# A change to a kernel

A Trainium2 kernel in Tile. Each change is traced through the code before it is run; then its result is given, and at the end why.

## The inputs

From the reference program:

~~~python
D_MODEL = 2048
BATCH = 1
SEQ = 256
DEPTH = 2
DEC_BATCH = 8
DEC_SEQ = 16
PAST_LEN = 128
CHUNK = 64
Q_BLOCK = 64
HEAD_DIM = 128
ATT_WIDTH = D_MODEL // 2
CONV_WIDTH = D_MODEL // 4
POOL_WIDTH = D_MODEL // 4
N_HEADS = ATT_WIDTH // HEAD_DIM
N_KV_HEADS = 2
KV_WIDTH = N_KV_HEADS * HEAD_DIM
N_IDX_HEADS = 16
IDX_DIM = 64
TOPK_MAX = 256
ROPE_THETA = 10000.0
CONV_K = 31
POOL_WINDOWS = (2, 4, 8, 16)
N_POOL_GROUPS = 4
POOL_GROUP = POOL_WIDTH // N_POOL_GROUPS
POOL_HIST = 15
PLE_DIM = 256
EPS = 1e-6
_SPLITS = (("q", ATT_WIDTH), ("k", KV_WIDTH), ("v", KV_WIDTH), ("qi", N_IDX_HEADS * IDX_DIM),
           ("ki", IDX_DIM), ("wi", N_IDX_HEADS), ("g_att", ATT_WIDTH), ("glu", 2 * CONV_WIDTH),
           ("g_conv", CONV_WIDTH), ("pool_in", POOL_WIDTH), ("g_pool", POOL_WIDTH))
N_IN = 2 * ATT_WIDTH + 2 * KV_WIDTH + N_IDX_HEADS * IDX_DIM + IDX_DIM + N_IDX_HEADS + 3 * CONV_WIDTH + 2 * POOL_WIDTH
kernel_name = "hybrid_stream_dsa_conv_pool"
def setup_inputs(seed: int = 0) -> dict:
    key = jax.random.key(seed)
    ks = jax.random.split(key, 24)
    nrm = lambda k, shape, s: jax.random.normal(k, shape, jnp.float32) * s
    return {
        "x_prompt": nrm(ks[0], (BATCH, SEQ, D_MODEL), 1.0),
        "x_sample": nrm(ks[1], (DEC_BATCH, DEC_SEQ, D_MODEL), 1.0),
        "p_prompt": nrm(ks[2], (DEPTH, BATCH, SEQ, PLE_DIM), 1.0),
        "p_sample": nrm(ks[3], (DEPTH, DEC_BATCH, DEC_SEQ, PLE_DIM), 1.0),
        "cache_k": nrm(ks[4], (DEPTH, DEC_BATCH, PAST_LEN, N_KV_HEADS, HEAD_DIM), 1.0),
        "cache_v": nrm(ks[5], (DEPTH, DEC_BATCH, PAST_LEN, N_KV_HEADS, HEAD_DIM), 1.0),
        "cache_kidx": nrm(ks[6], (DEPTH, DEC_BATCH, PAST_LEN, IDX_DIM), 1.0),
        "state_conv": nrm(ks[7], (DEPTH, DEC_BATCH, CONV_K - 1, CONV_WIDTH), 0.5),
        "state_pool": nrm(ks[8], (DEPTH, DEC_BATCH, POOL_HIST, POOL_WIDTH), 1.0),
        "norm_mix": 1.0 + nrm(ks[9], (DEPTH, D_MODEL), 0.05),
        "w_in": nrm(ks[10], (DEPTH, D_MODEL, N_IN), D_MODEL ** -0.5),
        "conv_w": nrm(ks[11], (DEPTH, CONV_K, CONV_WIDTH), CONV_K ** -0.5),
        "conv_b": nrm(ks[12], (DEPTH, CONV_WIDTH), 0.02),
        "conv_ln_g": 1.0 + nrm(ks[13], (DEPTH, CONV_WIDTH), 0.05),
        "conv_ln_b": nrm(ks[14], (DEPTH, CONV_WIDTH), 0.02),
        "conv_pw": nrm(ks[15], (DEPTH, CONV_WIDTH, CONV_WIDTH), CONV_WIDTH ** -0.5),
        "pool_w": nrm(ks[16], (DEPTH, N_POOL_GROUPS, POOL_GROUP, POOL_GROUP), POOL_GROUP ** -0.5),
        "pool_scale": 1.0 + nrm(ks[17], (DEPTH, POOL_WIDTH), 0.1),
        "w_out": nrm(ks[18], (DEPTH, D_MODEL, D_MODEL), D_MODEL ** -0.5),
        "norm_ple": 1.0 + nrm(ks[19], (DEPTH, D_MODEL), 0.05),
        "w_ple_gate": nrm(ks[20], (DEPTH, D_MODEL, D_MODEL), D_MODEL ** -0.5),
        "w_ple_proj": nrm(ks[21], (DEPTH, PLE_DIM, D_MODEL), PLE_DIM ** -0.5),
        "norm_final": 1.0 + nrm(ks[22], (D_MODEL,), 0.05),
    }
def setup_inputs(seed=0):
    import zlib
    import numpy as np
    out = dict(_drawn_inputs(seed))
    spreads = {}
    factors = {'conv_b': 4.811, 'conv_ln_g': 3.655, 'conv_ln_b': 8.0, 'norm_ple': 3.759}
    for name, (base, spread) in spreads.items():
        noise = np.random.default_rng([zlib.crc32(name.encode()), seed]).standard_normal(out[name].shape)
        drawn = base * np.exp(spread * noise) if base else spread * noise
        out[name] = __import__('jax').numpy.asarray(drawn.astype(out[name].dtype))
    for name, factor in factors.items():
        out[name] = (out[name] * factor).astype(out[name].dtype)
    return out
~~~

## The kernel

This version passes the check below. Parts that the changes do not touch are left out, as marked.

~~~python
from collections import deque
from contextlib import ExitStack
import concourse.bass as bass
import concourse.tile as tile
from concourse import mybir
from concourse._compat import with_exitstack
F32 = mybir.dt.float32
F32R = mybir.dt.float32r
BF16 = mybir.dt.bfloat16
AF = mybir.ActivationFunctionType
OP = mybir.AluOpType
AX = mybir.AxisListType.X
DEPTH = 2
D = 2048
KD = 16
TP = 256
NB = 8
TS = 16
N = TP + NB * TS
PAST = 128
KS = PAST + TS
EPS = 1e-6
CK = 31
WINDOWS = (2, 4, 8, 16)
HIST = 15
NEG = -3.0e38
# ... lines 27 to 40 stand in the diff
    nc = tc.nc
    V, A, G, T, S = nc.vector, nc.scalar, nc.gpsimd, nc.tensor, nc.sync
    const = ctx.enter_context(tc.tile_pool(name="const", bufs=1))
    wpool = ctx.enter_context(tc.tile_pool(name="w", bufs=1))
    act = ctx.enter_context(tc.tile_pool(name="act", bufs=1))
    psum = ctx.enter_context(tc.tile_pool(name="ps", bufs=1, space=bass.MemoryType.PSUM))
    dram = ctx.enter_context(tc.tile_pool(name="dr", bufs=1, space=bass.MemoryType.DRAM))
    pieces = []
    def add_piece(src, n):
        pieces.append((src, n))
    for i in range(4):
        add_piece(I["wpp"][0, i], 8)
    for l in range(DEPTH):
        at = 0
        for n, (kind, _) in enumerate(ORDER):
            if n == POOL_AT:
                add_piece(I["poolw"][l], 4)
            if n == CONV_AT:
                add_piece(I["convpw"][l, 0], 8)
                add_piece(I["convpw"][l, 1], 8)
            for _ in range(4 if kind == "v" else 2):
                add_piece(I["win"][l, at], 8)
                at += 1
        for i in range(32):
            add_piece(I["wout"][l, i], 8)
        for m in range(KD):
            if l > 0 and m % 4 == 0:
                add_piece(I["wpp"][l, m // 4], 8)
            add_piece(I["wple"][l, 2 * m], 8)
            add_piece(I["wple"][l, 2 * m + 1], 8)
    W = {}
# ... lines 72 to 78 stand in the diff
            src, n = pieces[i]
            r = wpool.tile([128, 8 * 128], F32, name="wraw", tag="wraw", bufs=RAWS)
            S.dma_start(out=r[:, :n * 128], in_=src)
            raw[i] = r
            st["dma"] += 1
    def w_split(upto):
        while st["split"] < min(upto, len(pieces)):
            i = st["split"]
            w_dma(i + 1)
            n = pieces[i][1] * 128
            r = raw.pop(i)
# ... lines 90 to 96 stand in the diff
        i = st["use"]
        st["use"] += 1
        w_split(i + 1)
        return W.pop(i)
    def w_ahead():
# ... lines 102 to 116 stand in the diff
        return vecs[:, l * 184 + off: l * 184 + off + n]
    NM, NP, CB, LG, LB, PS, CW, NF = 0, 16, 32, 36, 40, 44, 48, 172
    def tmp(shape=(128, N), name="t", bufs=6, dt=F32):
        return act.tile(list(shape), dt, name=name, tag="tmp" if name == "t" else name, bufs=bufs)
    def bank(tag):
        return psum.tile([128, 512], F32, name=tag, tag=tag, bufs=4)
    def stats(sumsq, n, out):
        ps = bank("sd")
        for i in range(3):
            T.matmul(ps[:, i:i + 1], sumsq.t[:, 128 * i:128 * i + 128], ones[:, 0:1], start=True, stop=True)
# ... lines 127 to 138 left out
        ps = bank("sd")
        for i in range(3):
            T.transpose(ps[:, 128 * i:128 * i + 128], y[:, i:i + 1].to_broadcast([128, 128]), ident)
        rb = act.tile([128, N], F32, name="rb", tag="rb", bufs=2)
        V.tensor_copy(rb, ps[:, :N])
        out["col"] = y
        out["rb"] = rb
    def split_scaled(x, g, hi, lo):
        A.activation(hi, x, AF.Copy, scale=g)
        V.scalar_tensor_tensor(lo, x, g, hi.bitcast(F32), OP.mult, OP.subtract)
    def split(x, hi, lo):
        A.activation(hi, x, AF.Copy)
        V.tensor_tensor(lo, x, hi.bitcast(F32), OP.subtract)
    class SumSq:
# ... lines 153 to 159 stand in the diff
            else:
# ... lines 161 to 167 stand in the diff
        def __init__(self, gen):
            self.g = gen
            self.done = False
        def step(self):
# ... lines 172 to 191 left out
        T.matmul(ps, hi_w, hx, start=first, stop=False)
        T.matmul(ps, hi_w, lx, start=False, stop=False)
        T.matmul(ps, lo_w, hx, start=False, stop=last)
    def mstep(xs, evac, gate):
        ps = bank("mm")
        for h in range(2):
            w_ahead()
            hi, lo = w_next()
            for j in range(8):
                k = 8 * h + j
                mm3(ps[:, :N], hi[:, 128 * j:128 * j + 128], lo[:, 128 * j:128 * j + 128], xs[k][0], xs[k][1],
                    k == 0, k == KD - 1)
# ... lines 204 to 206 left out
        pending.append(lambda: evac(ps))
    def ple_proj(i, phi, plo, put):
        w_ahead()
        hi, lo = w_next()
        for j in range(4):
            ps = bank("sd")
            for k in range(2):
                c = slice(256 * j + 128 * k, 256 * j + 128 * k + 128)
# ... lines 215 to 221 stand in the diff
        S.dma_start(out=t, in_=I["pT"][0, :, k])
        praw.append(t)
# ... lines 224 to 230 stand in the diff
        split(praw[k], phi[k], plo[k])
    xs, xt = [], []
    ss = SumSq()
    def x_in(k):
        x = buf("B", "hl"[k // 8], k % 8, f"x{k}", F32)
        S.dma_start(out=x, in_=I["xT"][k])
        xt.append(x)
    def x_split(k):
        hi = buf("A", "h", k, f"xh0_{k}")
        lo = buf("A", "l", k, f"xl0_{k}")
        split_scaled(xt[k], vec(0, NM + k), hi, lo)
        xs.append((hi, lo))
    x_dram = dram.tile([KD, 128, N], F32, name="x_dram")
    pp_dram = dram.tile([KD, 128, N], F32, name="pp_dram")
    def pp_out(m, ps):
        t = tmp()
        if m % 2:
            A.activation(t, ps[:, :N], AF.Copy)
        else:
            V.tensor_copy(t, ps[:, :N])
        S.dma_start(out=pp_dram[m], in_=t)
    for i in range(4):
        ple_proj(i, phi, plo, pp_out)
        for k in range(4 * i, 4 * i + 4):
# ... lines 255 to 270 stand in the diff
    for l in range(DEPTH):
        last = l == DEPTH - 1
        cur, oth = ("A", "B") if l % 2 == 0 else ("B", "A")
        flags = set()
        R = {}
        with ExitStack() as mixctx:
            mix = mixctx.enter_context(tc.tile_pool(name=f"mix{l}", bufs=1))
            def mt(shape, tag, bufs=1, dt=F32, name=None):
                return mix.tile(list(shape), dt, name=name or tag, tag=tag, bufs=bufs)
            tabs = {}
            def load_tab(i):
                tabs[i] = mt([128, 2, N], "tab", name=f"tab{i}")
# ... lines 283 to 289 stand in the diff
                S.dma_start(out=t, in_=I["selh"])
                A.activation(selh, t, AF.Copy)
            kiAB = mt([128, 2, N], "kipt", name="kiAB")
            G.memset(kiAB, 0.0)
            kT = [mt([128, N], f"kT{g}") for g in range(2)]
            Vt = mt([128, 3, 256], "Vt")
            qi = [buf(oth, "h", 8 + t, f"qi{l}_{t}", F32) for t in range(8)]
            qis = mt([128, NB, 8, TS], "qis", name="qis")
            qas = mt([128, NB, 8, TS], "qas")
            q = [buf(oth, "l", 8 + h, f"q{l}_{h}", F32) for h in range(8)]
            cacc = [None] * 4
            po = [None] * 4
            cat = {}
# ... lines 303 to 316 stand in the diff
            wi_s = mt([128, 2, NB], "wi_s")
            def ev_t0(ps):
                scale_tab(0)
                cosI, sinI = tabs[0][:, 0], tabs[0][:, 1]
                V.scalar_tensor_tensor(wiT, ps[96:112, :N], 1.0 / 32, R["rb"][96:112], OP.mult, OP.mult)
# ... lines 322 to 329 stand in the diff
                S.dma_start(out=O["kidx"][l, 0:32], in_=kiAB[0:32, 0, :])
                S.dma_start(out=O["kidx"][l, 32:64], in_=kiAB[64:96, 0, :])
                flags.add("t0")
            def ev_qi(t):
                def f(ps):
                    rope(ps, tabs[0][:, 0], tabs[0][:, 1], qi[t], qis[:, :, t, :])
                    if t == 7:
                        flags.add("qi")
                        load_tab(1)
                        scale_tab(1)
                return f
            def ev_k(g):
                def f(ps):
                    rope(ps, tabs[1][:, 0], tabs[1][:, 1], kT[g])
                    S.dma_start(out=O["k"][l, g], in_=kT[g])
                return f
            def ev_q(h):
                def f(ps):
                    rope(ps, tabs[1][:, 0], tabs[1][:, 1], q[h], qas[:, :, h, :])
                    flags.add(f"q{h}")
                return f
            u_t = {}
            def ev_gb(m):
                def f(ps):
                    t = tmp()
                    V.tensor_tensor(t, ps[:, :N], R["rb"], OP.mult)
                    th = mt([128, N], "gth", name="gth")
                    A.activation(th, t, AF.Tanh, scale=0.5)
                    R["gth"] = th
                return f
# ... lines 360 to 368 stand in the diff
                    t = tmp()
# ... lines 370 to 381 stand in the diff
                for m in range(4):
                    while f"ga{m}" not in flags:
                        yield
# ... lines 385 to 416 stand in the diff
                yield
                ln = {}
                yield from stats(ss, 512, ln)
# ... lines 420 to 423 left out
                for m in range(4):
                    d = tmp()
                    V.tensor_tensor(d, cacc[m], ln["rb"], OP.mult)
                    y = mt([128, N], "lnt", bufs=3)
                    A.activation(y, d, AF.Identity, bias=vec(l, LB + m), scale=vec(l, LG + m))
                    th = tmp()
                    A.activation(th, y, AF.Tanh, scale=0.5)
                    sv = mt([128, N], "lnt", bufs=3)
                    V.scalar_tensor_tensor(sv, th, 1.0, y, OP.add, OP.mult)
                    hi = buf(oth, "h", 4 + m, f"yh{l}_{m}")
                    lo = buf(oth, "h", 8 + m, f"yl{l}_{m}")
                    split(sv, hi, lo)
                    ys.append((hi, lo))
                    yield
                R["ys"] = ys
                flags.add("convy")
# ... lines 440 to 446 stand in the diff
            def ev_pi(g):
                def f(ps):
                    w = WINDOWS[g]
                    u = p_t[g]
                    us = u[:, HIST + TP:].rearrange("p (b j) -> p b j", b=NB)
                    rbs = R["rb"][:, TP:].rearrange("p (b j) -> p b j", b=NB)
                    V.tensor_tensor(u[:, HIST:HIST + TP], ps[:, :TP], R["rb"][:, :TP], OP.mult)
                    V.tensor_tensor(us[:, :, HIST:], ps[:, TP:N].rearrange("p (b j) -> p b j", b=NB), rbs, OP.mult)
                    S.dma_start(out=O["poolp"][l, g], in_=u[:, TP:TP + HIST])
                    S.dma_start(out=O["pools"][l, g], in_=u[:, HIST + TP:])
                    src = u
# ... lines 458 to 468 stand in the diff
                    ssv = src[:, HIST + TP:].rearrange("p (b j) -> p b j", b=NB)
                    V.tensor_tensor(r[:, :w - 1], src[:, HIST:HIST + w - 1], invc[:, :w - 1], OP.mult)
                    V.tensor_tensor(r[:, :w - 1], r[:, :w - 1], u[:, HIST:HIST + w - 1], OP.subtract)
                    V.scalar_tensor_tensor(r[:, w - 1:TP], src[:, HIST + w - 1:HIST + TP], 1.0 / w,
                                           u[:, HIST + w - 1:HIST + TP], OP.mult, OP.subtract)
                    V.scalar_tensor_tensor(r[:, TP:].rearrange("p (b j) -> p b j", b=NB), ssv[:, :, HIST:], 1.0 / w,
                                           us[:, :, HIST:], OP.mult, OP.subtract)
                    hi = buf(oth, "h", g, f"rh{l}_{g}")
                    lo = buf(oth, "l", g, f"rl{l}_{g}")
                    split(r, hi, lo)
                    r_t[g] = (hi, lo)
                return f
            def gate_out(ps, k, src, mul, half=False):
                g = tmp()
                V.scalar_tensor_tensor(g, ps[:, :N], 0.5, R["rb"], OP.mult, OP.mult)
                th = tmp()
# ... lines 485 to 488 left out
                V.scalar_tensor_tensor(c, src, mul, sg, OP.mult, OP.mult)
                hi = buf(oth, "h", k, f"ch{l}_{k}")
                A.activation(hi, c, AF.Copy)
                lo = buf(oth, "l", k, f"cl{l}_{k}")
                V.tensor_tensor(lo, c, hi.bitcast(F32), OP.subtract)
                cat[k] = (hi, lo)
            def ev_gp(g):
                return lambda ps: gate_out(ps, g, po[g], vec(l, PS + g))
            def ev_gc(m):
                return lambda ps: gate_out(ps, 4 + m, R["oc"][m], 0.5)
            def ev_gt(h):
# ... lines 500 to 506 stand in the diff
            masks = mt([128, KS], "masks", dt=BF16)
            def topk(work, n):
                v8 = mt([128, 8], "v8", bufs=2)
                for i in range(0, n, 8):
                    V.max(v8, work)
                    if n - i < 8:
                        V.memset(v8[:, n - i:], TAKEN)
                    V.match_replace(out=work, in_to_replace=v8, in_values=work, imm_value=TAKEN)
                    if i + 8 < n:
# ... lines 516 to 521 stand in the diff
                ps = bank("sd")
# ... lines 523 to 534 stand in the diff
                    yield
                for qt in range(2):
                    nk = 128 * (qt + 1)
                    acc = mt([128, TP], "sc", bufs=2)[:, :nk]
                    for t in range(8):
                        ps = bank("sd")
                        T.matmul(ps[:, :2 * nk].rearrange("p (a k) -> p a k", a=2),
                                 qi[t][:, 128 * qt:128 * qt + 128], kiAB[:, :, :nk], start=True, stop=True)
                        rl = mt([128, 512], "rp", bufs=2, name="rl")
                        A.activation(rl[:, :2 * nk], ps[:, :2 * nk], AF.Relu)
                        for j in range(2):
                            w = wi_tok[:, qt, 2 * t + j:2 * t + j + 1]
                            if t == 0 and j == 0:
                                V.tensor_scalar(acc, rl[:, :nk], w, None, OP.mult)
                            else:
                                V.scalar_tensor_tensor(acc, rl[:, j * nk:j * nk + nk], w, acc, OP.mult, OP.add)
                        yield
                    V.memset(acc[0:64, nk - 64:nk], NEG)
                    yield from topk(acc, 64)
                    V.tensor_scalar(maskp[qt], acc, TAKEN, OFF, OP.not_equal, OP.mult)
                    yield
                scp = bank("sd")
# ... lines 557 to 563 stand in the diff
                             stop=(b == NB - 1))
                kb = load_ki(0)
                yield
                before = None
                for b in range(NB):
                    nxt = load_ki(b + 1) if b + 1 < NB else None
                    ps = bank("sd")
                    T.matmul(ps[:, :2 * KS].rearrange("p (a k) -> p a k", a=2), qis[:, b].rearrange("p t j -> p (t j)"), kb,
                             start=True, stop=True)
                    if before is not None:
                        add_s(b - 1, before)
                    rl = mt([128, 512], "rp", bufs=2, name="rls")
# ... lines 576 to 582 stand in the diff
                flags.add("idx")
                sc = mt([128, TP], "sc", bufs=2)[:, :KS]
                V.tensor_copy(sc, scp[:, :KS])
                yield from topk(sc, KS // 4)
                V.tensor_scalar(masks, sc, TAKEN, OFF, OP.not_equal, OP.mult)
                def soft_p(qt, hp):
                    nk = 128 * (qt + 1)
                    g = hp // 2
                    ps = bank("sd")
                    for i in range(2):
# ... lines 593 to 600 stand in the diff
                    for i in range(2):
                        A.activation(p[:, i * nk:i * nk + nk], ps[:, i * nk:i * nk + nk], AF.Exp,
                                     bias=mx[:, i:i + 1], scale=SCALE, accum_out=sm[:, i:i + 1])
                    V.reciprocal(sm, sm)
                    for i in range(2):
                        V.tensor_scalar(p[:, i * nk:i * nk + nk], p[:, i * nk:i * nk + nk], sm[:, i:i + 1], None, OP.mult)
# ... lines 607 to 622 left out
                for g in range(2):
                    while f"q{4 * g + 3}" not in flags:
                        yield
                    for qt in range(2):
                        pt = mt([128, 2, 4, 128], "kipt", name="pt")
# ... lines 628 to 634 left out
                    yield
                def load_s(b):
                    c0 = TP + TS * b
# ... lines 638 to 644 stand in the diff
                    S.dma_start(out=vb, in_=I["cv"][l, b])
                    vn = vbn[0:TS, b % 2, 256:512]
                    S.dma_start(out=vn, in_=Vt[TS * b:TS * b + TS, 2, :])
                    return vb, vn
                def soft_s(b, kb):
                    ps = bank("sd")
                    T.matmul(ps[:, :KS], selh[:, b, :], masks, start=True, stop=False, skip_group_check=True)
# ... lines 652 to 659 stand in the diff
                    A.activation(p, ps[:, :KS], AF.Exp, bias=mx, scale=SCALE, accum_out=sm)
                    V.reciprocal(sm, sm)
                    V.tensor_scalar(p, p, sm, None, OP.mult)
                    return p
                def trans_s(p):
                    ps = bank("sd")
                    T.transpose(ps[:, 0:128], p[:, 0:128], ident)
                    T.transpose(ps[0:TS, 128:256], p[:, 128:KS], ident)
                    t = tmp()
                    pa, pn = t[:, 0:128], t[0:TS, 128:256]
                    A.activation(pa, ps[:, 0:128], AF.Copy)
                    A.activation(pn, ps[0:TS, 128:256], AF.Copy)
# ... lines 672 to 693 left out
            def v_step(gate):
                outs = [bank("mm")[:, 0:256] for _ in range(3)]
                for pc in range(4):
                    w_ahead()
                    hi, lo = w_next()
# ... lines 699 to 717 left out
            def pool_mm():
                hi, lo = w_next()
# ... lines 720 to 725 left out
            def conv_mm():
# ... lines 727 to 732 left out
                for m in range(4):
                    ps = bank("sd")
                    for k in range(4):
                        hi, lo = (a, b)[m // 2]
# ... lines 737 to 745 left out
            gate = lambda: "rb" in R
            evs = {"t0": lambda i: ev_t0, "qi": ev_qi, "k": ev_k, "q": ev_q, "gb": ev_gb, "ga": ev_ga, "pi": ev_pi,
                   "gp": ev_gp, "gc": ev_gc, "gt": ev_gt}
            stat_track = stats(ss, D, R)
            for n, (kind, i) in enumerate(ORDER):
                if n == POOL_AT:
                    pool_mm()
                if n == CONV_AT:
                    conv_mm()
                if kind == "v":
                    v_step(gate)
                    continue
                if kind == "ga":
                    pre_ga(i)
                if kind == "pi":
                    pre_pi(i)
                mstep(xs, evs[kind](i), gate)
                if n < 2:
                    next(stat_track, None)
            run_pending(gate)
        with ExitStack() as xctx:
            xp = xctx.enter_context(tc.tile_pool(name=f"x{l}", bufs=1))
            x = []
            for k in range(KD):
                t = xp.tile([128, N], F32, name=f"xr{l}_{k}", tag=f"xr{k}")
                S.dma_start(out=t, in_=I["xT"][k] if l == 0 else x_dram[k])
                x.append(t)
# ... lines 773 to 780 left out
            ss = SumSq()
            ys = [None] * KD
            def ev_out(m):
                def f(ps):
                    V.tensor_tensor(x[m], x[m], ps[:, :N], OP.add)
                    hi = buf(cur, "h", m, f"ph{l}_{m}")
                    lo = buf(cur, "l", m, f"pl{l}_{m}")
                    split_scaled(x[m], vec(l, NP + m), hi, lo)
                    ys[m] = (hi, lo)
                    ss.add(x[m])
# ... lines 791 to 797 left out
            ss2 = SumSq()
            xs2 = [None] * KD
            pps = {}
            def pp_keep(m, ps):
                pps[m] = xp.tile([128, N], F32, name="ppt", tag="ppt", bufs=6)
                A.activation(pps[m], ps[:, :N], AF.Copy)
            def ev_ple(m):
                def f(ps):
                    t = tmp()
                    V.tensor_tensor(t, ps[:, :N], R2["rb"], OP.mult)
                    th = tmp()
                    A.activation(th, t, AF.Tanh, scale=0.5)
# ... lines 810 to 816 stand in the diff
                        S.dma_start(out=x_dram[m], in_=x[m])
                        hi = buf(oth, "h", m, f"nh{l}_{m}")
                        lo = buf(oth, "l", m, f"nl{l}_{m}")
                        split_scaled(x[m], vec(l + 1, NM + m), hi, lo)
                        xs2[m] = (hi, lo)
                return f
            for m in range(KD):
                if l == 0:
                    pps[m] = xp.tile([128, N], F32, name="ppt", tag="ppt", bufs=6)
                    S.dma_start(out=pps[m], in_=pp_dram[m])
# ... lines 827 to 833 left out
            ss = ss2
            if last:
                RF = {}
                for _ in stats(ss, D, RF):
                    pass
                for k in range(KD):
                    eng = G if k % 3 == 2 else V
                    eng.tensor_tensor(x[k], x[k], RF["rb"], OP.mult)
                    S.dma_start(out=O["y"][k], in_=x[k])
# ... lines 843 to 858 stand in the diff
    pos = np.concatenate([np.arange(TP), PAST + np.tile(np.arange(TS), NB)]).astype(f)
    def table(half):
        e = (-np.arange(half, dtype=f) / f(half)).astype(f)
# ... lines 862 to 871 stand in the diff
    for n, w in (("q", 1024), ("k", 256), ("v", 256), ("qi", 1024), ("ki", 64), ("wi", 16), ("g_att", 1024),
                 ("glu", 1024), ("g_conv", 512), ("pool_in", 512), ("g_pool", 512)):
        off[n] = o
        o += w
    a = np.arange(128)
    half = np.concatenate([np.arange(32), 64 + np.arange(32), 32 + np.arange(32), 96 + np.arange(32)])
    start = {"q": off["q"], "k": off["k"], "gt": off["g_att"], "ga": off["glu"], "gb": off["glu"] + 512,
             "gc": off["g_conv"], "pi": off["pool_in"], "gp": off["g_pool"]}
    cols = []
    for kind, i in ORDER:
        if kind == "t0":
            cols.append(np.concatenate([off["ki"] + np.arange(32), off["ki"] + np.arange(32), off["ki"] + 32 + np.arange(32),
# ... lines 884 to 891 left out
def kernel(**inputs):
# ... lines 893 to 907 left out
    for (kind, i), cols in zip(ORDER, _columns()):
# ... lines 909 to 917 left out
    pw = g["conv_pw"].reshape(DEPTH, 4, 128, 4, 128).transpose(0, 2, 3, 1, 4)
    a["convpw"] = c(pw.reshape(DEPTH, 128, 2, 1024).transpose(0, 2, 1, 3))
    a["poolw"] = c(g["pool_w"].transpose(0, 2, 1, 3).reshape(DEPTH, 128, 512))
    ck = g["cache_kidx"].transpose(0, 1, 3, 2)
    z = np.zeros((DEPTH, NB, 32, PAST), f)
    k1, k2 = ck[:, :, :32], ck[:, :, 32:]
    a["ckiT"] = c(np.stack([np.concatenate([k1, z, k2, z], axis=2), np.concatenate([z, k1, z, k2], axis=2)], axis=3))
    a["ckT"] = c(g["cache_k"].transpose(0, 1, 4, 3, 2))
    a["cv"] = c(g["cache_v"].reshape(DEPTH, NB, PAST, 256))
    sc = np.zeros((DEPTH, 4, 128, NB, CK - 1 + TS), f)
    sc[..., :CK - 1] = g["state_conv"].reshape(DEPTH, NB, CK - 1, 4, 128).transpose(0, 3, 4, 1, 2)
    a["cstate"] = sc.reshape(DEPTH, 4, 128, -1)
# ... lines 930 to 936 stand in the diff
    for l in range(DEPTH):
# ... lines 938 to 944 stand in the diff
    outs = {"y": (KD, 128, N), "k": (DEPTH, 2, 128, N), "v": (DEPTH, 3, 128, 256), "kidx": (DEPTH, 64, N),
            "convp": (DEPTH, 4, 128, CK - 1), "convs": (DEPTH, 4, 128, NB * (CK - 1 + TS)),
            "poolp": (DEPTH, 4, 128, HIST), "pools": (DEPTH, 4, 128, NB * (HIST + TS))}
    nc = bacc.Bacc("TRN2", target_bir_lowering=False, num_devices=1)
    arrays = {f"in_{n}_dram": v for n, v in a.items()}
    I = {n: nc.dram_tensor(f"in_{n}_dram", v.shape, mybir.dt.from_np(v.dtype), kind="ExternalInput").ap()
         for n, v in a.items()}
    O = {n: nc.dram_tensor(f"out_{n}_dram", s, F32, kind="ExternalOutput").ap() for n, s in outs.items()}
    with tile.TileContext(nc, schedule_with_timeline_sim=True) as tc:
        hybrid_kernel(tc, I, O)
    r = run_bass_kernel_spmd(nc, [arrays], core_ids=[0]).results[0]
    o = {n: np.asarray(r[f"out_{n}_dram"]) for n in outs}
# ... lines 957 to 963 left out
    ps = o["pools"].reshape(DEPTH, 512, NB, HIST + TS)[..., TS:].transpose(0, 2, 3, 1)
# ... lines 965 to 972 left out
~~~

## The check

Each version is built for the chip and then run in the instruction-level simulator with its race detector on. The run must end, and the outputs must be finite and agree with the reference within bounds. A version can fail by a data race, a semaphore race, a deadlock, NaN or inf, wrong values, a read of memory that it has not written, or a refusal by the build. The simulator fills memory that was never written with NaN and refuses most reads of bytes that still belong to an earlier tile. Tile gives a tile its slot at its first write; tiles of one tag take their slots in the order in which the code first writes them, while other ready work may be reordered; a deadlock over slots is found when the kernel is built.

## Change 1, to the kernel above

~~~diff
--- before.py
+++ after.py
@@ -27,14 +27,13 @@
 TAKEN = -3.3e38
 OFF = -1.0e30
 SCALE = 128 ** -0.5
-UW = (CK - 1) + TP + NB * (CK - 1 + TS)
+HALO = CK - 1
 PW = HIST + TP + NB * (HIST + TS)
-ORDER = ([("t0", 0)] + [("qi", t) for t in range(8)] + [("pi", g) for g in (3, 2, 1, 0)]
-         + [("gb", 0), ("ga", 0), ("v", 0), ("gb", 1), ("ga", 1), ("k", 0), ("k", 1), ("q", 0), ("q", 1),
-            ("gb", 2), ("ga", 2), ("q", 2), ("q", 3), ("gb", 3), ("ga", 3), ("q", 4), ("q", 5), ("q", 6), ("q", 7)]
+ORDER = ([("t0", 0), ("gb", 0), ("ga", 0)] + [("qi", t) for t in range(8)] + [("gb", 1), ("ga", 1), ("v", 0)]
+         + [("pi", g) for g in (3, 2, 1, 0)] + [("k", 0), ("k", 1), ("gb", 2), ("ga", 2)] + [("q", h) for h in range(4)]
+         + [("gb", 3), ("ga", 3)] + [("q", h) for h in range(4, 8)]
          + [("gp", g) for g in range(4)] + [("gc", g) for g in range(4)] + [("gt", h) for h in range(8)])
-ON_POOL = {5, 7}
-POOL_AT = ORDER.index(("gb", 1))
+POOL_AT = ORDER.index(("gb", 3))
 CONV_AT = ORDER.index(("gc", 0))
 @with_exitstack
 def hybrid_kernel(ctx, tc, I, O):
@@ -72,7 +71,6 @@
     raw = {}
     st = {"dma": 0, "split": 0, "use": 0}
     RAWS, PARTS = 3, 4
-    on_pool = ON_POOL
     def w_dma(upto):
         while st["dma"] < min(upto, len(pieces)):
             i = st["dma"]
@@ -90,7 +88,7 @@
             hi = wpool.tile([128, 8 * 128], F32R, name="whi", tag="whi", bufs=PARTS)
             lo = wpool.tile([128, 8 * 128], F32R, name="wlo", tag="wlo", bufs=PARTS)
             A.activation(hi[:, :n], r[:, :n], AF.Copy)
-            (G if i in on_pool else V).tensor_tensor(lo[:, :n], r[:, :n], hi[:, :n].bitcast(F32), OP.subtract)
+            V.tensor_tensor(lo[:, :n], r[:, :n], hi[:, :n].bitcast(F32), OP.subtract)
             W[i] = (hi, lo)
             st["split"] += 1
     def w_next():
@@ -102,15 +100,12 @@
         i = st["use"]
         w_split(i + PARTS - 1)
         w_dma(i + PARTS - 1 + RAWS)
-    cst = const.tile([128, 1152], F32, name="cst")
+    cst = const.tile([128, 752], F32, name="cst")
     ident = cst[:, 0:128]
     selw = cst[:, 128:368]
-    emat = cst[:, 368:624]
-    dmask = cst[:, 624:752]
-    invc = cst[:, 752:768]
-    vecs = cst[:, 768:768 + 2 * 184]
+    invc = cst[:, 368:384]
+    vecs = cst[:, 384:384 + 2 * 184]
     ones = const.tile([128, 128], F32, name="ones")
-    onesm = const.tile([128, 128], F32, name="onesm")
     identb = const.tile([128, 128], BF16, name="identb")
     selh = const.tile([128, NB, 128], BF16, name="selh")
     def vec(l, off, n=1):
@@ -153,7 +148,7 @@
         def __init__(self):
             self.n = 0
             self.t = None
-        def add(self, x, eng=None, q=None):
+        def add(self, x, q=None):
             if self.t is None:
                 self.t = act.tile([128, N], F32, name="ss", tag="ss", bufs=2)
                 A.activation(self.t, x, AF.Square)
@@ -161,7 +156,7 @@
                 if q is None:
                     q = tmp()
                 A.activation(q, x, AF.Square)
-                (eng or G).tensor_tensor(self.t, self.t, q, OP.add)
+                V.tensor_tensor(self.t, self.t, q, OP.add)
     def buf(which, part, k, name, dt=F32R):
         return act.tile([128, N], dt, name=name, tag=f"{which}{part}{k}", bufs=1)
     class Track:
@@ -215,7 +210,6 @@
                 mm3(ps[:, :N], hi[:, c], lo[:, c], phi[k], plo[k], k == 0, k == 1)
             put(4 * i + j, ps)
     V.memset(ones, 1.0)
-    G.memset(onesm, 1.0 / 512)
     phi, plo, praw = [], [], []
     for k in range(2):
         t = buf("B", "h", 10 + k, f"praw{k}", F32)
@@ -224,7 +218,7 @@
         if k == 0:
             w_dma(1)
     w_dma(2)
-    S.dma_start(out=cst[:, 768:], in_=I["cst"][:, 768:])
+    S.dma_start(out=cst[:, 384:], in_=I["cst"][:, 384:])
     for k in range(2):
         phi.append(buf("B", "h", 8 + k, f"phi0_{k}"))
         plo.append(buf("B", "l", 8 + k, f"plo0_{k}"))
@@ -255,16 +249,12 @@
             x_in(k)
         for k in range(4 * i, 4 * i + 4):
             x_split(k)
-    S.dma_start(out=cst[:, :768], in_=I["cst"][:, :768])
+    S.dma_start(out=cst[:, :384], in_=I["cst"][:, :384])
     V.tensor_copy(identb, ident)
     def square_gen():
         for k in range(KD):
             q = buf("B", "l", 10 + k % 6, f"sq{k}", F32)
-            if k % 3 == 1:
-                G.tensor_tensor(q, xt[k], xt[k], OP.mult)
-                G.tensor_tensor(ss.t, ss.t, q, OP.add)
-            else:
-                ss.add(xt[k], V if k % 3 == 2 else G, q)
+            ss.add(xt[k], q)
             if k == 7:
                 yield
     tracks.append(Track(square_gen()))
@@ -283,7 +273,7 @@
                 S.dma_start(out=tabs[i], in_=I["tab"][i])
             def scale_tab(i):
                 for j in range(2):
-                    G.tensor_tensor(tabs[i][:, j], tabs[i][:, j], R["rb"], OP.mult)
+                    V.tensor_tensor(tabs[i][:, j], tabs[i][:, j], R["rb"], OP.mult)
             load_tab(0)
             if l == 0:
                 t = mt([128, NB, 128], "qas", name="selhf")
@@ -303,14 +293,15 @@
             def rope(ps, c, s, out, outs=None):
                 a = tmp()
                 b = tmp()
-                V.tensor_tensor(b[0:64], ps[64:128, :N], s[64:128], OP.mult)
-                V.tensor_tensor(b[64:128], ps[0:64, :N], s[0:64], OP.mult)
+                A.activation(b[0:64], ps[64:128, :N], AF.Copy)
+                A.activation(b[64:128], ps[0:64, :N], AF.Copy)
                 V.tensor_tensor(a, ps[:, :N], c, OP.mult)
+                V.tensor_tensor(b, b, s, OP.mult)
                 if outs is None:
-                    G.tensor_tensor(out, a, b, OP.add)
+                    V.tensor_tensor(out, a, b, OP.add)
                 else:
-                    G.tensor_tensor(out[:, :TP], a[:, :TP], b[:, :TP], OP.add)
-                    G.tensor_tensor(outs, a[:, TP:].rearrange("p (b j) -> p b j", b=NB),
+                    V.tensor_tensor(out[:, :TP], a[:, :TP], b[:, :TP], OP.add)
+                    V.tensor_tensor(outs, a[:, TP:].rearrange("p (b j) -> p b j", b=NB),
                                     b[:, TP:].rearrange("p (b j) -> p b j", b=NB), OP.add)
             wiT = mt([16, N], "gth", name="wiT")
             wi_tok = mt([128, 2, 16], "wi_tok")
@@ -322,8 +313,10 @@
                 a = tmp()
                 b = tmp()
                 V.tensor_tensor(a[0:96], ps[0:96, :N], cosI[0:96], OP.mult)
-                V.tensor_tensor(b[0:32], ps[64:96, :N], sinI[64:96], OP.mult)
-                V.tensor_tensor(b[64:96], ps[0:32, :N], sinI[0:32], OP.mult)
+                A.activation(b[0:32], ps[64:96, :N], AF.Copy)
+                A.activation(b[64:96], ps[0:32, :N], AF.Copy)
+                for r in (0, 64):
+                    V.tensor_tensor(b[r:r + 32], b[r:r + 32], sinI[r:r + 32], OP.mult)
                 for r in (0, 64):
                     V.tensor_tensor(kiAB[r:r + 32, 0, :], a[r:r + 32], b[r:r + 32], OP.add)
                     V.tensor_copy(kiAB[r + 32:r + 64, 1, :], kiAB[r:r + 32, 0, :])
@@ -360,9 +353,10 @@
             def pre_ga(m):
                 if m >= 2:
                     drain(lambda: f"conv{m - 2}" in flags)
-                u = mt([128, UW], "up", bufs=2, name="u")
-                G.memset(u[:, 0:30], 0.0)
-                S.dma_start(out=u[:, 30 + TP:], in_=I["cstate"][l, m])
+                u = mt([128, 24, HALO + TS], "up", bufs=2, name="u")
+                G.memset(u[:, 0, 0:30], 0.0)
+                G.memset(u[:, 1, 0:14], 0.0)
+                S.dma_start(out=u[:, 16:].rearrange("p b j -> p (b j)"), in_=I["cstate"][l, m])
                 u_t[m] = u
             def ev_ga(m):
                 def f(ps):
@@ -370,12 +364,12 @@
                     V.scalar_tensor_tensor(t, ps[:, :N], 0.5, R["rb"], OP.mult, OP.mult)
                     th = R["gth"]
                     u = u_t[m]
-                    us = u[:, 30 + TP:].rearrange("p (b j) -> p b j", b=NB)
-                    V.scalar_tensor_tensor(u[:, 30:30 + TP], th[:, :TP], 1.0, t[:, :TP], OP.add, OP.mult)
-                    V.scalar_tensor_tensor(us[:, :, 30:46], th[:, TP:].rearrange("p (b j) -> p b j", b=NB), 1.0,
-                                           t[:, TP:].rearrange("p (b j) -> p b j", b=NB), OP.add, OP.mult)
-                    S.dma_start(out=O["convp"][l, m], in_=u[:, TP:TP + 30])
-                    S.dma_start(out=O["convs"][l, m], in_=u[:, 30 + TP:])
+                    V.scalar_tensor_tensor(u[:, :, 30:46], th.rearrange("p (b j) -> p b j", b=24), 1.0,
+                                           t.rearrange("p (b j) -> p b j", b=24), OP.add, OP.mult)
+                    A.activation(u[:, 1:16, 14:30], u[:, 0:15, 30:46], AF.Copy)
+                    A.activation(u[:, 2:16, 0:14], u[:, 0:14, 32:46], AF.Copy)
+                    S.dma_start(out=O["convp"][l, m], in_=u[:, 15, 16:46])
+                    S.dma_start(out=O["convs"][l, m], in_=u[:, 16:].rearrange("p b j -> p (b j)"))
                     flags.add(f"ga{m}")
                 return f
             def conv_gen():
@@ -385,32 +379,26 @@
                     acc = buf(oth, "l", 4 + m, f"ca{l}_{m}", F32)
                     cacc[m] = acc
                     u = u_t[m]
-                    us = u[:, 30 + TP:].rearrange("p (b j) -> p b j", b=NB)
-                    as_ = acc[:, TP:].rearrange("p (b j) -> p b j", b=NB)
+                    av = acc.rearrange("p (b j) -> p b j", b=24)
                     for j in range(CK):
                         w = vec(l, CW + m * CK + j)
                         if j == 0:
-                            cb = vec(l, CB + m)
-                            V.tensor_scalar(acc[:, :TP], u[:, 0:TP], w, cb, OP.mult, OP.add)
-                            A.activation(as_, us[:, :, 0:16], AF.Identity, bias=cb, scale=w)
+                            V.tensor_scalar(av, u[:, :, 0:16], w, vec(l, CB + m), OP.mult, OP.add)
                         else:
-                            V.scalar_tensor_tensor(acc[:, :TP], u[:, j:j + TP], w, acc[:, :TP], OP.mult, OP.add)
-                            ct = mt([128, NB, TS], "ct", bufs=2)
-                            A.activation(ct, us[:, :, j:j + 16], AF.Copy, scale=w)
-                            G.tensor_tensor(as_, as_, ct, OP.add)
+                            V.scalar_tensor_tensor(av, u[:, :, j:j + 16], w, av, OP.mult, OP.add)
                         if j % 4 == 3:
                             yield
                     flags.add(f"conv{m}")
                 s = mt([128, N], "lnt", bufs=3)
                 s2 = mt([128, N], "lnt", bufs=3)
-                G.tensor_tensor(s, cacc[0], cacc[1], OP.add)
+                V.tensor_tensor(s, cacc[0], cacc[1], OP.add)
                 V.tensor_tensor(s2, cacc[2], cacc[3], OP.add)
-                G.tensor_tensor(s, s, s2, OP.add)
+                V.tensor_tensor(s, s, s2, OP.add)
                 yield
                 ps = bank("sd")
-                T.matmul(ps[:, :N], onesm, s, start=True, stop=True)
+                T.matmul(ps[:, :N], ones, s, start=True, stop=True)
                 for m in range(4):
-                    V.tensor_tensor(cacc[m], cacc[m], ps[:, :N], OP.subtract)
+                    V.scalar_tensor_tensor(cacc[m], ps[:, :N], -1.0 / 512, cacc[m], OP.mult, OP.add)
                 ss = SumSq()
                 for m in range(4):
                     ss.add(cacc[m])
@@ -440,7 +428,7 @@
             r_t = {}
             p_t = {}
             def pre_pi(g):
-                u = mt([128, PW], "up", bufs=2, name="pu")
+                u = mt([128, PW], "lnt", bufs=3, name="pu")
                 G.memset(u[:, 0:HIST], 0.0)
                 S.dma_start(out=u[:, HIST + TP:], in_=I["pstate"][l, g])
                 p_t[g] = u
@@ -458,11 +446,8 @@
                     d = 1
                     while d < w:
                         dst = mt([128, PW], "lnt", bufs=3, name="pps")
-                        ssv = src[:, HIST + TP:].rearrange("p (b j) -> p b j", b=NB)
-                        dsv = dst[:, HIST + TP:].rearrange("p (b j) -> p b j", b=NB)
                         lo = 2 * d - 1
-                        G.tensor_tensor(dst[:, lo:HIST + TP], src[:, lo:HIST + TP], src[:, lo - d:HIST + TP - d], OP.add)
-                        G.tensor_tensor(dsv[:, :, lo:], ssv[:, :, lo:], ssv[:, :, lo - d:HIST + TS - d], OP.add)
+                        V.tensor_tensor(dst[:, lo:], src[:, lo:], src[:, lo - d:PW - d], OP.add)
                         src = dst
                         d *= 2
                     r = tmp()
@@ -500,7 +485,7 @@
                 def f(ps):
                     if h == 0:
                         drain(lambda: "att" in flags)
-                    G.tensor_copy(q[h][:, TP:].rearrange("p (b j) -> p b j", b=NB), qas[:, :, h, :])
+                    A.activation(q[h][:, TP:].rearrange("p (b j) -> p b j", b=NB), qas[:, :, h, :], AF.Copy)
                     gate_out(ps, 8 + h, q[h], 1.0)
                 return f
             maskp = [mt([128, 128 * (i + 1)], f"maskp{i}", dt=BF16) for i in range(2)]
@@ -516,6 +501,8 @@
                         v8 = mt([128, 8], "v8", bufs=2)
                         if i % 16 == 8:
                             yield
+            em = mt([128, 384], "rp", bufs=2, name="em")
+            S.dma_start(out=em, in_=I["em"])
             def att_gen():
                 while "t0" not in flags:
                     yield
@@ -523,12 +510,12 @@
                 for i in range(2):
                     T.transpose(ps[:, 16 * i:16 * i + 16], wiT[:, 128 * i:128 * i + 128], ident[0:16, 0:16])
                 for j in range(2):
-                    T.matmul(ps[:, 128 + 128 * j:256 + 128 * j], emat[0:16, 128 * j:128 * j + 128], wiT[:, TP:],
+                    T.matmul(ps[:, 128 + 128 * j:256 + 128 * j], em[0:16, 128 * j:128 * j + 128], wiT[:, TP:],
                              start=True, stop=True)
                 V.tensor_copy(wi_tok.rearrange("p a b -> p (a b)"), ps[:, 0:32])
                 w2 = mt([128, 2, 128], "rp", bufs=2, name="w2")
                 V.tensor_tensor(w2, ps[:, 128:384].rearrange("p (j c) -> p j c", j=2),
-                                dmask[:, None, :].to_broadcast([128, 2, 128]), OP.mult)
+                                em[:, None, 256:384].to_broadcast([128, 2, 128]), OP.mult)
                 V.tensor_reduce(wi_s.rearrange("p a b -> p (a b)"),
                                 w2.rearrange("p j (b c) -> p (j b) c", b=NB), axis=AX, op=OP.add)
                 while "qi" not in flags:
@@ -557,7 +544,7 @@
                 def load_ki(b):
                     kb = mt([128, 2, KS], "kb", bufs=2, name="kib")
                     S.dma_start(out=kb[:, :, :PAST], in_=I["ckiT"][l, b])
-                    G.tensor_copy(kb[:, :, PAST:], kiAB[:, :, TP + TS * b:TP + TS * b + TS])
+                    A.activation(kb[:, :, PAST:], kiAB[:, :, TP + TS * b:TP + TS * b + TS], AF.Copy)
                     return kb
                 def add_s(b, rl):
                     T.matmul(scp[:, :KS], selw[:, 112 - TS * b:240 - TS * b], rl[:, :KS], start=(b == 0),
@@ -576,7 +563,7 @@
                     for j in range(2):
                         V.tensor_scalar(rl[:, j * KS:j * KS + KS], ps[:, j * KS:j * KS + KS], 0.0,
                                         wi_s[:, j, b:b + 1], OP.max, OP.mult)
-                    G.tensor_tensor(rl[:, :KS], rl[:, :KS], rl[:, KS:2 * KS], OP.add)
+                    V.tensor_tensor(rl[:, :KS], rl[:, :KS], rl[:, KS:2 * KS], OP.add)
                     before, kb = rl, nxt
                     yield
                 add_s(NB - 1, before)
@@ -593,8 +580,8 @@
                         o = ps[:, i * nk:i * nk + nk]
                         T.matmul(o, q[2 * hp + i][:, 128 * qt:128 * qt + 128], kT[g][:, :nk], start=True, stop=False)
                         T.matmul(o, identb, maskp[qt], start=False, stop=True)
-                    mx = mt([128, 2], "mx", bufs=3)
-                    sm = mt([128, 2], "sm", bufs=3)
+                    mx = mt([128, 2], "mx", bufs=2)
+                    sm = mt([128, 2], "sm", bufs=2)
                     V.tensor_reduce(mx, ps[:, :2 * nk].rearrange("p (a k) -> p a k", a=2), axis=AX, op=OP.max)
                     V.tensor_scalar(mx, mx, -SCALE, None, OP.mult)
                     p = mt([128, 512], "rp", bufs=2, name="pp")[:, :2 * nk]
@@ -638,7 +625,7 @@
                     kb = mt([128, 2, KS], "kb", bufs=2, name="kkb")
                     S.dma_start(out=kb[:, :, :PAST], in_=I["ckT"][l, b])
                     for g in range(2):
-                        G.tensor_copy(kb[:, g, PAST:], kT[g][:, c0:c0 + TS])
+                        A.activation(kb[:, g, PAST:], kT[g][:, c0:c0 + TS], AF.Copy)
                     return kb
                 def load_v(b):
                     vb = vbn[:, b % 2, 0:256]
@@ -652,8 +639,8 @@
                     for g in range(2):
                         T.matmul(ps[64 * g:64 * g + 64, :KS], qas[:, b, 4 * g:4 * g + 4].rearrange("p h j -> p (h j)"), kb[:, g, :],
                                  start=False, stop=True, skip_group_check=True)
-                    mx = mt([128, 2], "mx", bufs=3, name="mxs")[:, 0:1]
-                    sm = mt([128, 2], "sm", bufs=3, name="sms")[:, 0:1]
+                    mx = mt([128, 2], "mx", bufs=2, name="mxs")[:, 0:1]
+                    sm = mt([128, 2], "sm", bufs=2, name="sms")[:, 0:1]
                     V.tensor_reduce(mx, ps[:, :KS], axis=AX, op=OP.max)
                     V.tensor_scalar(mx, mx, -SCALE, None, OP.mult)
                     p = mt([128, 512], "rp", bufs=2, name="pps")[:, :KS]
@@ -810,7 +797,7 @@
                     v = tmp()
                     V.scalar_tensor_tensor(v, th, 1.0, pps.pop(m), OP.add, OP.mult)
                     V.scalar_tensor_tensor(x[m], v, 0.5, x[m], OP.mult, OP.add)
-                    ss2.add(x[m], V if m >= KD - 2 else G)
+                    ss2.add(x[m])
                     if last:
                         A.activation(x[m], x[m], AF.Copy, scale=vec(0, NF + m) if m < 12 else vec(1, NF + m - 12))
                     else:
@@ -843,16 +830,17 @@
 def _constants():
     import numpy as np
     f = np.float32
-    c = np.zeros((128, 768), f)
+    c = np.zeros((128, 384), f)
+    em = np.zeros((128, 384), f)
     c[:, 0:128] = np.eye(128)
     r = np.arange(128)
     for p in range(128):
         c[p, 128 + 112 + p % 16] = 1
     for h in range(16):
         t, j = divmod(h, 2)
-        c[h, 368 + 128 * j + 16 * t:368 + 128 * j + 16 * t + 16] = 1
-    c[:, 624:752] = (r[:, None] % 16 == r[None, :] % 16)
-    c[:, 752:768] = f(1) / (np.arange(16) + 1).astype(f)
+        em[h, 128 * j + 16 * t:128 * j + 16 * t + 16] = 1
+    em[:, 256:384] = (r[:, None] % 16 == r[None, :] % 16)
+    c[:, 368:384] = f(1) / (np.arange(16) + 1).astype(f)
     selh = np.zeros((128, NB, 128), f)
     for b in range(NB):
         selh[:, b, :] = (r[:, None] // 16 == b) & (r[:, None] % 16 == r[None, :] % 16)
@@ -862,10 +850,10 @@
         freq = (10000.0 ** e.astype(np.float64)).astype(f)
         ang = (freq[:, None] * pos[None, :]).astype(f).astype(np.float64)
         ang = np.tile(ang, (128 // half, 1))
-        sign = np.where(r < 64, 1.0, -1.0)[:, None]
+        sign = np.where(r < 64, -1.0, 1.0)[:, None]
         return np.cos(ang).astype(f), (np.sin(ang) * sign).astype(f)
     tab = np.stack([*table(32), *table(64)], axis=1)
-    return c, selh, np.ascontiguousarray(tab.reshape(128, 2, 2, N).transpose(1, 0, 2, 3))
+    return c, em, selh, np.ascontiguousarray(tab.reshape(128, 2, 2, N).transpose(1, 0, 2, 3))
 def _columns():
     import numpy as np
     off, o = {}, 0
@@ -930,7 +918,7 @@
     sp = np.zeros((DEPTH, 4, 128, NB, HIST + TS), f)
     sp[..., :HIST] = g["state_pool"].reshape(DEPTH, NB, HIST, 4, 128).transpose(0, 3, 4, 1, 2)
     a["pstate"] = sp.reshape(DEPTH, 4, 128, -1)
-    cst, selh, tab = _constants()
+    cst, a["em"], selh, tab = _constants()
     col = lambda v: v.reshape(-1, 128).T
     parts = [cst]
     nf = col(g["norm_final"])
@@ -938,7 +926,7 @@
         cw = g["conv_w"][l].reshape(CK, 4, 128).transpose(2, 1, 0).reshape(128, 4 * CK)
         parts += [col(g["norm_mix"][l]), col(g["norm_ple"][l]), col(g["conv_b"][l]), col(g["conv_ln_g"][l]),
                   col(g["conv_ln_b"][l]), col(g["pool_scale"][l]), cw]
-        parts.append(nf[:, :12] if l == 0 else np.concatenate([nf[:, 12:], np.zeros((128, 24), f)], axis=1))
+        parts.append(nf[:, :12] if l == 0 else np.concatenate([nf[:, 12:], np.zeros((128, 8), f)], axis=1))
     a["cst"] = c(np.concatenate(parts, axis=1))
     a["selh"] = selh
     a["tab"] = tab
~~~

### Trace

1. Hunks in order.
 - `UW` becomes `HALO`; `ORDER` is rearranged (`gb`/`ga` 0 right after `t0`, `pi` after `v`); `POOL_AT` moves to `("gb", 3)`; `ON_POOL` is dropped.
 - Weight `lo`, `SumSq`, `scale_tab` and many adds go from G to V; `onesm` is removed.
 - `cst` shrinks from 1152 to 752 columns; `emat` and `dmask` move to `em`, tag `rp`.
 - `rope` and `ev_t0` do the half swap with ScalarE copies, and the sine sign in `_constants` flips.
 - `u` of the convolution becomes `[128, 24, 46]` in tag `up`; `ev_ga` and `conv_gen` use 24 blocks.
 - `pre_pi` moves `pu` from tag `up` (2 slots) to tag `lnt` (3 slots); the pool doubling becomes one add over the whole width.
 - `q` tails and key tails are copied by ScalarE; `mx` and `sm` have 2 slots instead of 3; `cst` padding 24 becomes 8.

2. Constants. Is 752 right? 384 + 2 * 184 = 752. Per layer the vectors are 172 + 12 = 184; layer 1 has 4 + 8 = 12 final columns. The new `zeros((128, 8))` matches. The old width was 768 + 184 + 200 = 1152, also consistent. `invc` at 368:384 agrees on both sides. Both DMAs together write 0:384 and 384:752.

3. Rotary sign. Formerly `b[0:64]` was `ps[64:128] * s[64:128]` with sign -1 in rows 64 and up. Now it is a copy of `ps[64:128]` times `s[0:64]`, and rows under 64 have -1. The angles of the two halves are equal through `np.tile`. In `ev_t0`, rows 0:32 get the negative sine and rows 64:96 the positive. Rows 32:64 of `b` are neither written nor read there. ScalarE reads PSUM legally.

4. Convolution blocks. Block b holds its 16 values at 30:46, the previous block at 14:30, and the last 14 of block b-2 at 0:14. Block 0 has 0:30 zeroed, block 1 has 0:14 zeroed; blocks 2 to 15 come from `u[:, 0:14, 32:46]`. The copies read columns 30:46 and write under 30, so they do not overlap. Blocks 16 to 23 come from `cstate`, whose 30:46 is overwritten after the load. The tail `u[:, 15, 16:46]` is the last 30 prompt values. Taps read `j:j+16`, at most 30:46. All are written.

5. Layer-norm mean. `ones` sums, and `-1.0 / 512` times the PSUM value plus `cacc` subtracts the mean. One PSUM input, one SBUF input: equal arithmetic.

6. `em` in tag `rp`. The order of first writes is `em`, `w2`, then `rl`. `em` is read by the two matmuls and the multiply into `w2`, all before the first `rl`. Does the third `rp` tile block? `em` has no later reader, so its slot frees.

7. `gth`: one slot, first `wiT`, then the `gth` of `gb` 0, now much nearer. The readers of `wiT` are the transposes and matmuls of `att_gen`, which wait for flag `t0`, and the matmuls for `em`. None of them needs the new `gth`, so even if traced later they can be issued first. The track-stepping lines are left out, so no failure follows from this.

8. Tag `lnt`, three slots. Users are `pu`, `pps`, and the `s`, `s2`, `y`, `sv` of `conv_gen`. The last four come only after all four convolutions, hence after `ga` 3, later than `pi`. The question is how many tiles of `pu` and `pps` must live together.
 Loop: for `pi`, `pre_pi(i)` runs, then `mstep(...)`. `mstep` ends with `pending.append(lambda: evac(ps))`, so the evacuation of `pi` g cannot run inside its own `mstep`. Nothing between that append and the next `pre_pi` runs pending work, since `next(stat_track, None)` is limited to `n < 2`.
 So the trace is: `pre_pi(3)` writes `pu`3 by `G.memset` and DMA; `mstep` for 3 appends `ev_pi(3)`; `pre_pi(2)` writes `pu`2; only afterwards can `ev_pi(3)` be traced.

9. `ev_pi(3)` by hand, w = 16.
 - d = 1: `dst` a takes slot three and reads `pu`3. Slots now: `pu`3, `pu`2, a. Full.
 - d = 2: `dst` b needs a slot. Can `pu`3 leave? `r` still reads it through `u[:, HIST:HIST + w - 1]` and `us[:, :, HIST:]`, and those instructions also read the final `src`, which comes after b. Can `pu`2 leave? Its reads are in `ev_pi(2)`, whose own `pps` tiles come after b in the tag's order of first writes. Can a leave? Its reader is the add that writes b.
 Each release thus needs b to be written, and b needs a release. That is a cycle.

10. Could reordering avoid it? Tiles of one tag are first written in code order, so `pu`2 has its slot before a and b; it cannot be postponed. Before the change, `pu`3 and `pu`2 sat in the two slots of `up`, leaving `lnt` for two alternating `pps` tiles plus one spare. The same cycle would need only w >= 4, and g = 3 is first in line. The unseen bodies of `run_pending` and of lines 204 to 206 can only delay the evacuation further, which does not help.

11. Remaining places. The full-width doubling mixes neighbouring segments, but d = 2 reads from column 1, written at d = 1 from column 1, and so on up to 15; the outputs read from HIST onward see only their own 16 columns. Values are right. `mx` and `sm` with 2 slots are short-lived in the printed code. Space: `up` grows by 2 * 450 * 4 = 3600 bytes, while `cst` gives back 1600, `onesm` 512 and `ct` 1024, a growth of about 460 bytes; the total cannot be formed. Moving adds from G to V raises no operand problem: the Trainium skill's PSUM page bars only GpSimd from PSUM and limits VectorE to one PSUM tensor input, which holds here.

12. Weighing. Constants, rotary, convolution and pooling arithmetic close. The slot cycle in `lnt` holds on every order of issue and would be found when the kernel is built, in layer 0 at the d = 2 tile of `pi` 3. The forecast is a deadlock over slots.

Verdict before the run: it deadlocks (chance of passing: 4 in 100).

### Result

The version deadlocked.

~~~text
DeadlockException: Deadlock detected!
Tile vbn_3809 (needed by I-3987, InstDMACopy from kernel.py::632) is waiting for a slot of tag 'qis' of pool 'mix0' (bufs=1); all of that tag's slots are held by qis_410.
Tile pps_1792 (needed by I-1793, InstTensorTensor from kernel.py::450) is waiting for a slot of tag 'lnt' of pool 'mix0' (bufs=3); all of that tag's slots are held by pps_1790, pu_1662, pu_1752.
Tile mm_2224 (needed by I-2231, InstMatmult from kernel.py::187) is waiting for a slot of tag 'mm' (without tag= or offset=, a tile's tag is its name) of pool 'ps' (bufs=4); all of that tag's slots are held by mm_1862, mm_1964, mm_2055, mm_2143.
Tile whi_2310 (needed by I-2312, InstActivation from kernel.py::90) is waiting for a slot of tag 'whi' (without tag= or offset=, a tile's tag is its name) of pool 'w' (bufs=4); all of that tag's slots are held by whi_2144, whi_2188, whi_2225, whi_2269.
Tile wraw_2314 (needed by I-2315, InstDMACopy from kernel.py::79) is waiting for a slot of tag 'wraw' (without tag= or offset=, a tile's tag is its name) of pool 'w' (bufs=3); all of that tag's slots are held by wraw_2192, wraw_2229, wraw_2273.
Tile kib_2869 (needed by I-2871, InstActivation from kernel.py::547) is waiting for a slot of tag 'kb' of pool 'mix0' (bufs=2); all of that tag's slots are held by kib_2747, kib_2829.
If the tiles on a line above must be live at the same time, raise bufs= for their tag or give some of them another tag.
  line 941, in kernel: with tile.TileContext(nc, schedule_with_timeline_sim=True) as tc:
~~~

## Trying a fix

Steps 8 to 10 found this fault: `pu_1662` and `pu_1752` are the inputs of `pi` 3 and 2, `pps_1790` the d = 1 tile, `pps_1792` the d = 2 tile. Returning `pu` to `up` leaves `lnt` three rotating slots and enlarges no tag.

~~~diff
--- before.py
+++ after.py
@@ -429,5 +429,5 @@
             p_t = {}
             def pre_pi(g):
-                u = mt([128, PW], "lnt", bufs=3, name="pu")
+                u = mt([128, PW], "up", bufs=2, name="pu")
                 G.memset(u[:, 0:HIST], 0.0)
                 S.dma_start(out=u[:, HIST + TP:], in_=I["pstate"][l, g])
~~~

The `up` order becomes `u` 0, `u` 1, `pu` 3, 2, 1, 0, `u` 2, `u` 3. The first two `pu` tiles wait for convolutions 0 and 1, whose taps need no pooling result; later ones wait for `ev_pi`. A `pu` has 519 columns against 1104 in `u`, so no space is added. Risks are the left-out track code and a second fault, such as the 460-byte growth or another slot wait. A pass is likelier than not. Chance of passing: 77 in 100.

The patched version passed the check.

The pass confirms that, once `pu` leaves `lnt`, no slot cycle remains and no fault stood behind it; the patched version was not run on a chip. The patch cures the fault: the `pu` tiles no longer hold slots that the doubling needs. The first two `pu` tiles now wait for the last uses of `u` 0 and `u` 1. One line of the change is given up. The column counts in the try, 519 and 1104, need no correcting. That `pu_1662` and `pu_1752` belong to `pi` 3 and 2 fits the tracing order.

## Why change 1 failed

Tiles of one tag are first written in code order, and a slot frees only after its tile's last use, read or write. `mstep` defers the evacuation, so a tile filled by `pre_pi` overlaps its successor, and both must be counted with a source and a destination of the doubling. Before the change, `pu` had the two slots of `up`, and the three of `lnt` served the doublings and, later, the layer-norm tiles of `conv_gen`.

On a chip. The build stops while the instructions are being ordered, so no program exists and nothing reaches a chip.

The trace in hindsight. The forecast was right, and steps 8 and 9 decided it. Two details are false, and neither carries the verdict. Step 9 says that the instructions reading `u` also read the final `src`; the subtract of `u[:, HIST:HIST + w - 1]` reads `r`, which was formed from that `src`, so the order it relies on still holds. Step 11 says that the Trainium skill's PSUM page bars only GpSimd from PSUM; that page bars DMA as well. The sum in step 11 holds for the terms it names, 3600 - 1600 - 512 - 1024 = 464 bytes, but it leaves out the slot that `mx` and `sm` each give up.

Step 7 named the left-out track-stepping lines, so its doubt could not be closed from print. Step 10 did not need the unseen bodies: the append comes after lines 204 to 206, so they cannot run the evacuation of their own step. The patched version keeps the nearer `gth`, `em` in `rp`, the two-slot `mx` and `sm`, the block layout of `u` and the rotary signs, and it passed the check, so those doubts close.

To carry over. When a prefetched tile is moved into a tag shared with a ping-pong chain, count the prefetched tiles traced before the deferred consumer runs, plus the chain's source and destination, against `bufs`.
